# A change to a kernel

A Trainium2 kernel in raw Bass. Each change is traced through the code before it is run; then its result is given, and at the end why.

## The inputs

From the reference program:

~~~python
D_MODEL = 1024
BATCH = 1
SEQ = 256
DEPTH = 2
GRID_W = 64
CTX_LEN = 256
EPS = 1e-6
N_BRANCH = 4
BRANCH_W = 512
POOL_GROUPS = 4
POOL_GC = BRANCH_W // POOL_GROUPS
POOL_WINDOWS = (2, 4, 8, 16)
DIFF_HEADS = 4
DIFF_DH = 64
DIFF_DV = BRANCH_W // DIFF_HEADS
DIFF_QBLOCK = 128
ROPE_BASE = 10000.0
SGU_GROUPS = 4
SGU_GC = BRANCH_W // SGU_GROUPS
SGU_CHUNK = 128
NA_HEADS = 8
NA_DH = BRANCH_W // NA_HEADS
NA_WIN_R = 8
NA_WIN_C = 16
N_EXPERTS = 16
EC_CAPACITY = 2
D_EXPERT = 1024
COL_SIZES = (
    DIFF_HEADS * 2 * DIFF_DH,
    BRANCH_W,
    BRANCH_W,
    BRANCH_W,
    DIFF_HEADS * 2 * DIFF_DH,
    BRANCH_W,
    BRANCH_W,
    BRANCH_W,
    BRANCH_W,
    N_BRANCH * D_MODEL,
)
KV_COLS = sum(COL_SIZES[:4])
IN_COLS = sum(COL_SIZES)
kernel_name = "hybrid_gated_branch_dit_block"
_drawn_inputs = setup_inputs
def setup_inputs(seed: int = 0) -> dict:
    key = jax.random.key(seed)
    ks = jax.random.split(key, 24)
    nrm = lambda k, shape, s: jax.random.normal(k, shape, jnp.float32) * s
    D, L, E, F = D_MODEL, DEPTH, N_EXPERTS, D_EXPERT
    return {
        'x': nrm(ks[0], (BATCH, SEQ, D), 1.0),
        'c': nrm(ks[1], (BATCH, D), 1.0),
        'ctx': nrm(ks[2], (BATCH, CTX_LEN, D), 1.0),
        'c_ctx': nrm(ks[3], (D,), 1.0),
        'w_mod': nrm(ks[4], (L, D, 6 * D), 0.5 * D ** -0.5),
        'b_mod': nrm(ks[5], (L, 6 * D), 0.02),
        'norm1_g': 1.0 + nrm(ks[6], (L, D), 0.02),
        'norm2_g': 1.0 + nrm(ks[7], (L, D), 0.02),
        'w_in': nrm(ks[8], (L, D, IN_COLS), D ** -0.5),
        'pool_w': nrm(ks[9], (L, POOL_GROUPS, POOL_GC, POOL_GC), POOL_GC ** -0.5),
        'pool_scale': 1.0 + nrm(ks[10], (L, BRANCH_W), 0.1),
        'diff_lambda': nrm(ks[11], (L, 4, DIFF_DH), 0.1),
        'diff_subln_g': 1.0 + nrm(ks[12], (L, DIFF_DV), 0.02),
        'sgu_norm_g': 1.0 + nrm(ks[13], (L, BRANCH_W), 0.02),
        'sgu_w': nrm(ks[14], (L, SGU_GROUPS, SGU_CHUNK, SGU_CHUNK), SGU_CHUNK ** -0.5),
        'sgu_b': 1.0 + nrm(ks[15], (L, SGU_GROUPS, SGU_CHUNK), 0.1),
        'na_rpb': nrm(ks[16], (L, NA_HEADS, 2 * NA_WIN_R - 1, 2 * NA_WIN_C - 1), 0.1),
        'w_br': nrm(ks[17], (L, N_BRANCH, BRANCH_W, D), BRANCH_W ** -0.5),
        'w_out': nrm(ks[18], (L, D, D), D ** -0.5),
        'router_w': nrm(ks[19], (L, D, E), D ** -0.5),
        'moe_w1': nrm(ks[20], (L, E, D, F), D ** -0.5),
        'moe_w3': nrm(ks[21], (L, E, D, F), D ** -0.5),
        'moe_w2': nrm(ks[22], (L, E, F, D), F ** -0.5),
        'final_g': 1.0 + nrm(ks[23], (D,), 0.02),
    }
def setup_inputs(seed=0):
    import zlib
    import numpy as np
    out = dict(_drawn_inputs(seed))
    spreads = {}
    factors = {'norm1_g': 5.33,
     'norm2_g': 5.848,
     'diff_lambda': 3.451,
     'diff_subln_g': 8.0,
     'sgu_norm_g': 8.0,
     'sgu_b': 3.22,
     'na_rpb': 8.0,
     'final_g': 2.908}
    for name, (base, spread) in spreads.items():
        noise = np.random.default_rng([zlib.crc32(name.encode()), seed]).standard_normal(out[name].shape)
        drawn = base * np.exp(spread * noise) if base else spread * noise
        out[name] = __import__('jax').numpy.asarray(drawn.astype(out[name].dtype))
    for name, factor in factors.items():
        out[name] = (out[name] * factor).astype(out[name].dtype)
    return out
~~~

## The kernel

This version passes the check below. Parts that the changes do not touch are left out, as marked.

~~~python
import math
from contextlib import ExitStack
import numpy as np
import concourse.bass as bass
from concourse import mybir
D = 1024
T = 256
L = 2
GRID_W = 64
NBR = 4
E = 16
CAP = 2 * T // E
# ... lines 13 to 16 left out
KD = D // 128
MQ = 256
PQ = D // MQ
# ... lines 20 to 26 left out
GROUPS = [("su", "f", 3584), ("sv", "t", 4096), ("pz", "f", 3072), ("dk", "f", 0), ("dv", "t", 512),
          ("nk", "f", 1024), ("nv", "t", 1536), ("dq", "f", 2048), ("nq", "f", 2560)]
KV = ("dk", "dv", "nk", "nv")
# ... lines 30 to 35 left out
KV_CHUNKS = 4 * (1 + max(i for i, g in enumerate(GROUPS) if g[0] in KV))
# ... lines 37 to 81 left out
    def at(self, layer, count):
        return self.sem, sum(self.per_layer[:layer]) + count
def streams(l):
    return 2 if l < L - 1 else 1
def by_engine(units):
    n = {"act": 0, "dve": 0}
    for u in units:
        if "by" in u:
            n[u["by"]] += 1
            u["nth"] = n[u["by"]]
    return units, n
def w_units(l):
    units, later, nw, na, nt = [], [], 0, 0, 0
    for i, (name, kind, col) in enumerate(GROUPS):
        wide = name in KV or streams(l) == 2
        tiles = 4 if wide else 2
        for ch in range(4):
            q = 4 * i + ch
            if kind == "f":
                units.append(dict(kind="w", name=name, ch=ch, q=q, tokens=2 * T if wide else T, bank=nw % 4,
                                  by="act" if name == "su" or q % 2 else "dve"))
                nw += 1
            else:
                units.append(dict(kind="part", name=name, ch=ch, q=q, banks=[(nw + m) % 4 for m in range(tiles)]))
                if ch == 3:
                    for m in range(tiles):
                        nt += m < tiles - 1
                        units.append(dict(kind="tile", name=name, m=m, q=q, bank=(nw + m) % 4, last=m == tiles - 1,
                                          sums=nt, by="act" if name == "sv" or m % 2 else "dve"))
                    nw += tiles
            for u in later:
                units.append(dict(u, bank=4 + na % 3))
                na += 1
            later = []
            if name in ("dk", "dq") and ch % 2:
                later.append(dict(kind="rope", name=name, pair=ch // 2, by="dve"))
            if (name, ch) in POOL_AFTER:
                later.append(dict(kind="pool", name="pz", g=POOL_AFTER.index((name, ch)), by="act"))
            if name == "dk":
                later.append(dict(kind="f", name="su", g=ch, by="dve"))
    units += [dict(u, bank=4 + (na + n) % 3) for n, u in enumerate(later)]
    return by_engine(units)
def splits_here(u):
    return u["kind"] == "w" or (u["kind"] == "part" and u["ch"] < 3) or (u["kind"] == "tile" and u["last"])
def attention_blocks(l):
    return [(kind, s, qt, h) for kind in ("diff", "na") for s in range(streams(l)) for qt in range(2)
            for h in range(4)]
def attention_slots(l):
    return len(attention_blocks(l)) + 6
def tr_units(l):
    blocks = attention_blocks(l)
    nb = len(blocks)
    units = []
    for i in range(attention_slots(l)):
        if i >= 7 and (i - 7) % 4 == 0 and (i - 7) // 4 < nb // 8:
            units.append(dict(kind="o", g=(i - 7) // 4, by="act", slot=i))
        if 0 <= i - 1 < nb:
            units.append(dict(kind="p", b=i - 1, a=0, by="act", slot=i))
            if blocks[i - 1][0] == "na":
                units.append(dict(kind="p", b=i - 1, a=1, by="dve", slot=i))
    for t, u in enumerate(units):
        u["t"] = t
    return by_engine(units)
def summed_mods(l):
    return [(l, 3), (l, 4), (l, 2)] + ([(l + 1, 0), (l + 1, 1)] if l + 1 < L else [])
def late_mod(l):
    return [(l, 5)]
# ... lines 149 to 178 stand in the diff
    half, slots = NBR * KD // 2, attention_slots(l)
    steps = []
    for n in range(2 * half):
        u = dict(n=n, p=n // KD, v=n % KD, att=[])
        if n < half:
            u["att"] = list(range(n * slots // half, (n + 1) * slots // half))
        steps.append(u)
    return steps
def unit_events(u):
    events = [("gates", 0), ("gates", 1), ("proj", None)]
    n, k, order = len(u["att"]), len(events), []
    for i, e in enumerate(events):
        order.append(e)
        order += [("att", u["att"][j]) for j in range(n) if (j + 1) * k // n - 1 == i]
    return order
def paired(v, k):
    return v.rearrange("t (j p r) -> t j r p", p=128, r=4)[:, k // 4, k % 4, :]
def build(nc, A, out):
    f32, f32r = mybir.dt.float32, mybir.dt.float32r
    ACT = mybir.ActivationFunctionType
    ALU = mybir.AluOpType
    AX = mybir.AxisListType
    ds = bass.ds
    ctx = ExitStack()
    with ctx:
        def sb(name, shape, dt=f32, where=ctx):
            return where.enter_context(nc.sbuf_tensor(name, shape, dt))
        def signal(name, *per_layer):
            return Signal(ctx.enter_context(nc.semaphore(name)), list(per_layer))
        def counter(name):
            return ctx.enter_context(nc.semaphore(name))
        ring_par = sb("ring_par", [128, 8192])
        ring = ring_par[:, 0:NSLOT * 1024].rearrange("p (a b) -> p a b", a=NSLOT)
        par = ring_par[:, NSLOT * 1024:NSLOT * 1024 + P_ALL]
        with ExitStack() as rounded:
            x_work_r = sb("x_work_r", [128, 4 * D + 9 * 512], f32r, rounded)
            arena_r = sb("arena_r", [128, 8, 2048], f32r, rounded)
            nab_r = sb("nab_r", [128, 8 * 6 * GRID_W], f32r, rounded)
        x_work = sb("x_work", [128, 4 * D + 9 * 512])
        x = x_work[:, 0:4 * D].rearrange("p (a b) -> p a b", a=4)
        work = x_work[:, 4 * D:].rearrange("p (a b) -> p a b", a=9)
        arena = sb("arena", [128, 8, 2048])
        nab_all = sb("nab", [128, 8 * 6 * GRID_W])
        cst = sb("cst", [128, C_ALL])
        stay = sb("stay", [128, S_ALL])
        bm = sb("bm", [128, 2, MQ])
        small = sb("small", [128, 256])
        cond = sb("cond", [128, KD, 32])
        ones_of = sb("ones_of", [128, 2, 32])
        modp = sb("modp", [128, 2, MQ])
        modA = sb("modA", [128, 2, 2, KD])
        modB = sb("modB", [128, 2, 2, KD])
        rwm = sb("rwm", [128, 2, KD * E + E])
        rconst = sb("rconst", [128, 4, 2 * E])
        lgt = sb("lgt", [128, 4, E])
        lgT = sb("lgT", [128, 128])
        shT = sb("shT", [128, 128])
        selp = sb("selp", [128, 256])
        rex = sb("rex", [128, 4, E])
        aff = sb("aff", [128, 2, 2, E])
        msk = sb("msk", [128, 2, 2 * E])
        place = sb("place", [128, 2, 2, E])
        with ExitStack() as mixers:
            wr = sb("wr", [128, 2, 2, 1024], f32r, mixers)
            hTr = sb("hTr", [128, 2, KD, 2 * T], f32r, mixers)
        with ExitStack() as moe:
            e_wr = sb("e_wr", [128, 2, 2048], f32, moe)
            e_h = sb("e_h", [128, 4, 2048], f32, moe)
        PS = ctx.enter_context(nc.psum_tensor("PS", [128, 8, 512], f32))
        def query_tiles(v):
            return v.rearrange("p (q c) -> p q c", c=128)
        def tiles_turned(v):
            return query_tiles(v)[:, :, ::-1]
        def unit_of(i, n=1):
            return arena[:, i:i + n, :].rearrange("p a b -> p (a b)")
        region = {nm: unit_of(i).rearrange("p (a b) -> p a b", a=4)
                  for nm, i in (("pz", 0), ("dq", 1), ("su", 2), ("nq", 3), ("sv", 3), ("dk", 4), ("nk", 5),
                                ("dv", 6), ("nv", 7))}
        branches = unit_of(0, 4).rearrange("p (i k t) -> p i k t", i=NBR, k=4)
        nab = nab_all[:, :].rearrange("p (h n) -> p h n", h=8)
        split_hi = {2: 4, 1: 5, 3: 4}
        br_hi_of = [{i: arena_r[:, u, :].rearrange("p (k t) -> p k t", k=4) for i, u in split_hi.items()},
                    {2: arena_r[:, 0, :].rearrange("p (k t) -> p k t", k=4)[:, :, T:],
                     1: arena_r[:, 1, :].rearrange("p (k t) -> p k t", k=4)[:, :, T:],
                     3: x_work_r[:, 4 * D + 4 * 512:4 * D + 6 * 512].rearrange("p (k t) -> p k t", k=4)}]
        br_lo_of = {i: arena_r[:, i, :].rearrange("p (k t) -> p k t", k=4) for i in split_hi}
        wbr_early = arena_r[:, 6, :].rearrange("p (a b c) -> p a b c", a=2, b=2)
        wbr_late = nab_r[:, 0:2048].rearrange("p (a b c) -> p a b c", a=2, b=2)
        x_flat = x[:, :, :].rearrange("p a b -> p (a b)")
        mT = [x_flat[:, :].rearrange("p (k t) -> p k t", k=KD),
              unit_of(2, 2).rearrange("p (k t) -> p k t", k=KD)[:, :, T:]]
        by_stream = hTr[:, :, :, :].rearrange("p a k t -> p (a k t)").rearrange("p (s a k t) -> p s a k t", s=2, a=2, k=KD)
        def tokens_of(l, part, k, t0, t1):
            if l == 0:
                return hTr[:, part, k, t0:t1]
            if t1 - t0 > T:
                return by_stream[:, :, part, k, :]
            return by_stream[:, t0 // T, part, k, t0 % T:t0 % T + t1 - t0]
        def stream_of(l, part, ks, s):
            return hTr[:, part, ks, s * T:(s + 1) * T] if l == 0 else by_stream[:, s, part, ks, :]
        g1b = unit_of(6).rearrange("p (a b) -> p a b", a=2)
        htmp = unit_of(6).rearrange("p (a b) -> p a b", a=4)
        g2r = unit_of(7)[:, 0:D]
        xn = work[:, 0:8, :].rearrange("p (m a) b -> p m (a b)", m=4)
        xT = xn
        def at_tile(m):
            return (m + 2) % 4
        sq_junk = nab_all[:, 2048:3072]
        espace = [unit_of(0, 2), unit_of(2, 2), unit_of(4, 2), e_wr[:, :, :].rearrange("p a b -> p (a b)"),
                  e_h[:, 0:2, :].rearrange("p a b -> p (a b)"), e_h[:, 2:4, :].rearrange("p a b -> p (a b)")]
        xspace = [ring_par[:, 0:4096], ring_par[:, 4096:8192], x_work[:, 2 * D:2 * D + 4096]]
        xsT = unit_of(6)[:, 0:1024].rearrange("p (a b) -> p a b", a=KD)
        hid = unit_of(6)[:, 1024:2048]
        sil = unit_of(7)[:, 1024:2048]
        toks = sil
        hidT = nab_all[:, 0:1024].rearrange("p (a b) -> p a b", a=KD)
        ysb = nab_all[:, 1024:2048]
        late_w = nab_all[:, 0:2048].rearrange("p (a b) -> p a b", a=2)
# ... lines 297 to 304 stand in the diff
            return work[:, first:first + 2, :].rearrange("p a b -> p (a b)")
        combT = nab_all[:, 2048:2304].rearrange("p (a b) -> p a b", a=2)
        selg = nab_all[:, 2560:2816].rearrange("p (a b) -> p a b", a=2)
        afR = unit_of(6)[0:32, 256:768].rearrange("p (a b) -> p a b", a=2)
        top = unit_of(6)[0:32, 768:800]
        fin_out = unit_of(0, 1)
        fin_gain = e_wr[:, 0, 0:D]
        ident = cst[:, C_ID:C_ID + 128]
        cosT, sinT = cst[:, C_COS:C_COS + T], cst[:, C_SIN:C_SIN + T]
        iota1 = cst[:, C_IOTA:C_IOTA + CAP]
        ss, ms, rstd = small[:, 0:4], small[:, 4:8], small[:, 8:12]
        half = small[:, 12:16]
        nmx = small[:, 16:20].rearrange("p (a b) -> p a b", a=2)
        rs = small[:, 20:24].rearrange("p (a b) -> p a b", a=2)
        rr = small[:, 24:32].rearrange("p (a b) -> p a b", a=4)
        lam = small[:, 32:40]
        subg = small[:, 40:41]
        oss, oms, orstd = small[:, 44:48], small[:, 48:52], small[:, 52:56]
        vst = small[:, 56:80].rearrange("p (a b) -> p a b", a=4)
        vmv = small[:, 80:88].rearrange("p (a b) -> p a b", a=4)
        vms, vrstd = small[:, 88:92], small[:, 92:96]
        rmx, rsum, rinv = small[:, 128:132], small[:, 132:136], small[:, 136:140]
        p_t = work[:, 0:4, :].rearrange("p (a b) c -> p a b c", a=2)
        at = work[:, 4:6, :]
        on = work[:, 6, :]
        sgt = work[:, 7:9, :]
        mix_tmp = lambda c: unit_of(7)[:, 512 * (c % 4):512 * (c % 4) + 512]
        NT = [2 * streams(l) for l in range(L)]
        norms = [(0, 0, 2), (0, 1, streams(0)), (1, 0, 2), (1, 1, streams(1)), (2, 0, 1)]
        loaded = [counter(f"slot_loaded{i}") for i in range(NSLOT)]
        late_loaded = [counter(f"late_loaded{i}") for i in range(KD - NSLOT)]
        e_loaded = [counter(f"expert_loaded{i}") for i in range(ESLOT)]
        e_freed = [counter(f"expert_freed{i}") for i in range(ESLOT)]
        extra_loaded = [counter(f"extra_loaded{i}") for i in range(max(EXTRA))]
        last_loaded = [counter(f"last_loaded{i}") for i in range(4)]
        extra_used = counter("extra_used")
        consts_loaded = counter("consts_loaded")
        x_loaded = counter("x_loaded")
        par_loaded = [counter(f"par_loaded{l}") for l in range(L)]
        bias_loaded = counter("bias_loaded")
        gate_bias_loaded = [counter(f"gate_bias_loaded{l}") for l in range(L)]
        bias_masked = signal("bias_masked", 1, 1)
        half_ready = counter("half_ready")
        cond_ready = counter("cond_ready")
        MOD0 = 2
        SUMMED = [len(summed_mods(l)) for l in range(L)]
        MODS = [SUMMED[l] + len(late_mod(l)) for l in range(L)]
        MS = [MOD0 + MODS[0], MODS[1]]
        BY_Q, BY_N = [list(v) for v in zip(*[chunk_plan(l) for l in range(L)])]
        PLAN_Q, PLAN_N = [list(v) for v in zip(*[sum_plan(l) for l in range(L)])]
        mod_step = signal("mod_step", KD * (MOD0 + 1), KD)
        mod_taken = signal("mod_taken", *[KD * n for n in SUMMED])
        mod_total = signal("mod_total", *SUMMED)
        def first_summed(l):
            return MOD0 if l == 0 else 0
        def step_of(l, n, k):
            return KD * (n if l == 0 and n < MOD0 else first_summed(l)) + k + 1
        mod_part = signal("mod_part", *MS)
        mod_cols = signal("mod_cols", 3, 1)
        scale_cols = counter("scale_cols")
        mod_ready = signal("mod_ready", 3, 1)
        MODULATED = [(0, 1), (0, 3), (0, 2), (1, 1)]
        NGD = [32 * streams(l) for l in range(L)]
        gate_store = nc.dram_tensor("gate_store", (L, 2, 2, PQ, MQ), f32).ap()
# ... lines 369 to 378 left out
        NN = [2 * n for _, _, n in norms]
        sq_done = signal("sq_done", *NN)
        mean_done = signal("mean_done", norms[0][2], 0, norms[2][2], 0, 2)
        rstd_done = signal("rstd_done", *[n for _, _, n in norms[:4]], 2)
# ... lines 383 to 393 left out
        aux_sum = signal("aux_sum", *[sum(u["kind"] in AUX for u in us) for us, _ in WU])
        tile_sum = signal("tile_sum", *[max(u.get("sums", 0) for u in us) for us, _ in WU])
        w_act = signal("w_act", *[n["act"] for _, n in WU])
        w_dve = signal("w_dve", *[n["dve"] for _, n in WU])
        dve_step = counter("dve_step")
# ... lines 399 to 413 left out
        tr_made = signal("tr_made", *[len(u) for u, _ in TU])
        at_act = signal("at_act", *[n["act"] for _, n in TU])
        at_dve = signal("at_dve", *[n["dve"] for _, n in TU])
# ... lines 417 to 504 left out
        def in_pieces(l, s):
            return sum(n == s for _, n in EARLY_LOADS[l]) * (PIECES - 1)
# ... lines 507 to 542 left out
        def mod_of(l, n):
# ... lines 544 to 547 left out
            return (summed_mods(l) + late_mod(l))[n]
# ... lines 549 to 579 left out
        def _(sync):
# ... lines 581 to 584 left out
            def load_items(lo, hi):
                for n in range(lo, hi):
                    kind, l, idx, _ = items[n]
# ... lines 588 to 590 left out
                    if kind == "mod":
                        ml, part = mod_of(l, idx // KD)
                        src = w_mod_v[ml, :, idx % KD, part * D:(part + 1) * D]
# ... lines 594 to 605 left out
            def load_late(l):
                sync.wait_ge(*projs.at(l, NM))
                ml, part = mod_of(l, MS[l] - 1)
                for k in range(NSLOT, KD):
                    sync.dma_start(late_w[:, k - NSLOT, :],
                                   w_mod_v[ml, :, k, part * D:(part + 1) * D]).then_inc(late_loaded[k - NSLOT], 16)
# ... lines 612 to 631 left out
            for n, (kind, l, idx, _) in enumerate(items):
                if kind == "chunk" and idx == NW + 3:
                    gates_out[n] = (l, first_summed(l) + summed_mods(l).index((l, 2)))
                if kind == "chunk" and idx == NW + HALF + 7:
                    gates_back[n] = (l, first_summed(l) + summed_mods(l).index((l, 2)))
# ... lines 637 to 645 left out
            for l in range(L):
# ... lines 647 to 652 left out
                def load_slot(i, n, first, pieces=1, c=0):
                    _, s, turn = e_place(l, n, first)
                    width = 4 * D // pieces
# ... lines 656 to 661 left out
                    elif first and turn == 0:
                        sync.wait_ge(*(projs.at(l, 3 * KD), m_lo.at(l, KD), pv.at(l, NB[l]), mix_sum.at(l, 2 * NT[l]),
                                       mix_sum.at(l, 2 * NT[l]), chunk_sum.at(l, KV_CHUNKS))[s])
# ... lines 665 to 667 left out
                def load_extra(n, pieces=1, c=0):
                    e = n - ESLOT
                    width = 4 * D // pieces
# ... lines 671 to 679 left out
                def load_last():
                    for g0 in range(0, G, 2):
                        for hh in range(2):
                            for g in (g0, g0 + 1):
                                n = 5 * G + g
                                _, s, turn = e_place(l, n, False)
# ... lines 686 to 702 left out
                done_early = [n for _, n in early]
# ... lines 704 to 721 left out
                    load_slot(NP[l] - 1, n, False)
                load_last()
                sync.wait_ge(extra_used, sum(EXTRA[:l + 1]))
            sync.wait_ge(e_freed[3], freed_before(L, 3))
            sync.dma_start(fin_gain, A["final_g"]).then_inc(consts_loaded, 16)
            out_v = out.rearrange("o (m p) d -> p (o m) d", p=128)
            for m in range(2):
                sync.wait_ge(fin_act, m + 1)
                sync.wait_ge(fin_dve, m + 1)
                sync.dma_start(out_v[:, m, :], fin_out[:, m * D:(m + 1) * D]).then_inc(out_stored, 16)
            sync.wait_ge(out_stored, 32)
        @block.tensor
        def _(pe):
            def mm(o, a, b, first, last):
                return nc.tensor.matmul(o, a, b, start=first, stop=last)
            def take(key):
                slot, use = item_at[key]
                pe.wait_ge(loaded[slot], 16 * (use + 1))
                return ring[:, slot, :]
            def three(o, wh, wl, ah, al, first, last, weights_move):
                if weights_move:
                    mm(o, ah, wh, first, False)
                    mm(o, ah, wl, False, False)
                    return mm(o, al, wh, False, last)
                mm(o, wh, ah, first, False)
                mm(o, wh, al, False, False)
                return mm(o, wl, ah, False, last)
            def mod_post(l, n):
                part = mod_of(l, n)[1]
                if part % 3 == 2:
                    return
                pe.wait_ge(*mod_part.at(l, n + 1))
                col = 256 + 32 * (part // 3) + 16 * (part % 3)
                turned = PS[:, 7, col:col + 16].rearrange("p (j c s) -> p c j s", j=PQ, c=2)
                for c in range(2):
                    half_row = modp[:, n % 2, c::2] if part > 2 else modp[:, n % 2, c * 128:(c + 1) * 128]
                    i = mm(turned[:, c, :, :], half_row, cst[:, C_SELC:C_SELC + 8], True, True)
                if l == 0 and n == 0:
                    i.then_inc(scale_cols, 1)
                elif part % 3 == 1 or (l == 0 and n < MOD0):
                    i.then_inc(mod_cols.sem, 1)
            def mod_chunk(l, n, k):
                if ("mod", l, KD * n + k) in item_at:
                    w = take(("mod", l, KD * n + k))
                else:
                    pe.wait_ge(late_loaded[k - NSLOT], 16 * (l + 1))
                    w = late_w[:, k - NSLOT, :]
                if k == 0 and n:
                    pe.wait_ge(*mod_part.at(l, n))
                mod_products(l, n, cond[:, k, :], w, k == 0, k == KD - 1).then_inc(mod_step.sem, 1)
            def mod_products(l, n, stationary, w, first, last):
                o = PS[:, mod_bank(l, n), 0:MQ]
                by_fours = w.rearrange("q (a p b c) -> q a b p c", a=2, b=2, c=2)
                for j in range(PQ):
                    if mod_of(l, n)[1] in (3, 4):
                        dst = o[32 * j:32 * j + 32, :].rearrange("q (p c) -> q p c", c=2)
                        src = by_fours[:, j // 2, j % 2, :, :]
                    else:
                        dst, src = o[32 * j:32 * j + 32, :], w[:, j * MQ:(j + 1) * MQ]
                    i = nc.tensor.matmul(dst, stationary, src, start=first, stop=last,
                                         tile_position=(0, 32 * j), skip_group_check=True)
                return i
            def mod_sum(l, a):
                n = first_summed(l) + a
                pe.wait_ge(*mod_taken.at(l, KD * (a + 1)))
                if n:
                    pe.wait_ge(*mod_part.at(l, n))
                ns = mod_streams(l, a)
                for s in range(ns):
                    i = mod_products(l, n, ones_of[:, s, :], weighted(l, a, s), s == 0, s == ns - 1)
                i.then_inc(mod_total.sem, 1)
            def mod_work(l, plan, u):
                sums, turns, _ = plan[l]
                if u in turns:
                    mod_post(l, first_summed(l) + turns[u])
                if u in sums:
                    mod_sum(l, sums[u])
            def transposes(l, banks):
                for s, kp in banks:
                    pe.wait_ge(*xn_ready.at(2 * l, 1 + max(tile_order(2 * l).index(2 * s + j) for j in range(2))))
                    for kk in range(2):
                        for j in range(2):
                            k = 2 * kp + kk
                            i = nc.tensor.transpose(PS[:, 4 * s + kp, kk * T + j * 128:kk * T + (j + 1) * 128],
                                                    xn[:, at_tile(2 * s + j), k * 128:(k + 1) * 128], ident)
                    i.then_inc(xt_ready.sem, 1)
            pe.wait_ge(consts_loaded, 32)
            pe.wait_ge(cond_ready, 2)
            pe.wait_ge(half_ready, 4)
            def keep_warm(n, bank):
                for _ in range(n):
                    mm(PS[:, bank, 0:128], ident, ident, True, True)
            for k in range(KD):
                mod_chunk(0, 0, k)
                if k > 2:
                    transposes(0, tr_banks(0)[k - 3:k - 2])
            mod_chunk(0, 1, 0)
            mod_post(0, 0)
            for k in range(1, KD):
                keep_warm(2, 5)
                mod_chunk(0, 1, k)
            transposes(0, tr_banks(0)[5:6])
            mod_post(0, 1)
            keep_warm(4, 6)
            pe.wait_ge(*mod_ready.at(0, 1))
            for l in range(L):
                NS = streams(l)
                tok = NS * T
                transposes(l, tr_banks(l)[6:] if l == 0 else tr_banks(l)[:4])
                units, counts = WU[l]
                held = {}
                def free(bank):
                    if bank in held:
                        o = held[bank]
                        pe.wait_ge(*own(o, w_act, w_dve).at(l, o["nth"]))
                def first_chunks(*us):
                    pe.wait_ge(*tmp_act.at(0, 1))
                    keep_warm(8, 0)
                    for c, kp in ((0, 0), (0, 1), (1, 0), (0, 2), (1, 1), (0, 3), (1, 2), (1, 3)):
                        if kp == 0:
                            pe.wait_ge(*w_lo.at(0, c + 1))
                        if c == 0:
                            pe.wait_ge(*h_lo.at(0, 2 * kp + 2))
                        for k in (2 * kp, 2 * kp + 1):
                            i = three(PS[:, us[c]["bank"], 0:us[c]["tokens"]], wr[:, c, 0, k * 128:(k + 1) * 128],
                                      wr[:, c, 1, k * 128:(k + 1) * 128], hTr[:, 0, k, 0:us[c]["tokens"]],
                                      hTr[:, 1, k, 0:us[c]["tokens"]], k == 0, k == KD - 1, False)
                        if kp == 3:
                            i.then_inc(chunk_sum.sem, 1)
                        if (c, kp) == (0, 0):
                            keep_warm(4, 4)
                for u in units:
                    if u["kind"] == "tile":
                        held[u["bank"]] = u
# ... lines 856 to 1020 left out
                pe.wait_ge(*mod_ready.at(l, 3 if l == 0 else 1))
# ... lines 1022 to 1064 left out
                def keep_busy(n):
                    for _ in range(n):
# ... lines 1067 to 1149 left out
                def expert(i, first, last, w, between=None):
# ... lines 1151 to 1153 left out
                    for j in range(2):
# ... lines 1155 to 1157 left out
                        for two in range(0, G, 2):
# ... lines 1159 to 1164 left out
                            for kk in range(4):
# ... lines 1166 to 1168 left out
                                for h in range(2):
                                    for g in (two, two + 1):
                                        extra, s, _ = e_place(l, n + g, first)
                                        space = espace[s] if extra is None else xspace[extra]
                                        for st in range(NS):
                                            r = st * W + g * CAP
                                            ins = nc.tensor.matmul(
                                                PS[r:r + CAP, bank + h, :], src[:, k, r:r + CAP],
                                                space[:, kk * D + h * 512:kk * D + (h + 1) * 512],
# ... lines 1178 to 1183 left out
                    extra, s, _ = e_place(l, n - 1, first)
# ... lines 1185 to 1234 left out
        def _(act):
# ... lines 1236 to 1261 left out
            def part_high(l, t):
# ... lines 1263 to 1266 left out
                    s, kp, _ = mod_pairs(l)[t]
# ... lines 1268 to 1282 left out
            def modulate(l, upto):
                act.wait_ge(*mod_ready.at(*MODULATED[l]))
# ... lines 1285 to 1302 left out
            for l in range(L):
# ... lines 1304 to 1314 left out
                for u in units:
# ... lines 1316 to 1329 left out
                    if u["kind"] == "tile":
                        act.wait_ge(*(chunk_sum.at(l, u["q"] + 1) if u["last"] else tile_sum.at(l, u["sums"])))
# ... lines 1332 to 1347 left out
                def attention(i_):
                    for u in tr:
                        if u["slot"] == i_ and u["kind"] == "o":
                            _, s, qt, _ = blocks[4 * u["g"]]
# ... lines 1352 to 1362 left out
                    elif (i_ - 5) % 4 == 0 and 0 <= g < NG[l]:
                        _, s, qt, _ = blocks[4 * g]
# ... lines 1365 to 1506 left out
            for m in range(2):
                act.wait_ge(*rstd_done.at(4, m + 1))
                act.wait_ge(fin_scaled, m + 1)
                o_ = fin_out[:, m * D:m * D + 512]
                nc.scalar.activation(o_, o_, ACT.Copy, scale=rstd[:, m:m + 1]).then_inc(fin_act, 1)
        @block.gpsimd
        def _(pool):
# ... lines 1514 to 1518 left out
            def load_bias(l):
                pool.dma_start(nab_all[:, :], A["na_rpb"][l]).then_inc(bias_loaded, 16)
# ... lines 1521 to 1528 left out
            def norm_roots(nn, n_streams):
                for s in range(n_streams):
                    pool.wait_ge(*sq_done.at(nn, 2 * s + 2))
                    c = norm_pair(nn, s)
                    inverse_root(ss[:, c], ms[:, c], rstd[:, c], 2, 1.0 / D, rstd_done.sem)
# ... lines 1534 to 1540 left out
            for l in range(L):
# ... lines 1542 to 1549 left out
                if l == 0:
                    roots(2 * l, 0, 1)
                    slot0, _ = item_at["chunk", 0, 0]
# ... lines 1553 to 1564 left out
                inverse_root(vmv[:, 0:2 * NS, 1], vms, vrstd, 2 * NS, 1.0, v_rstd.sem)
                n = last_of(WU[l][0], "pz", "w")
                pool.wait_ge(*w_act.at(l, n["act"]))
                pool.wait_ge(*w_dve.at(l, n["dve"]))
                pool.wait_ge(consts_loaded, 48)
                PW = T + 16
                za, zb = (work[:, 2 * i_:2 * i_ + 2, :].rearrange("p a b -> p (a b)")[:, 0:2 * PW].rearrange(
                    "p (s t) -> p s t", s=2) for i_ in (0, 1))
                for g, w in enumerate(POOL_W):
                    z = region["pz"][:, g, 0:tok].rearrange("p (s t) -> p s t", s=NS)
                    step(pool.memset(za[:, 0:NS, 0:8], 0.0))
                    step(pool.memset(za[:, 0:NS, T + 8:PW], 0.0))
                    step(pool.tensor_copy(za[:, 0:NS, 8:8 + T], z))
                    cur, nxt, n, span = za, zb, PW, 1
                    while span < w:
                        n -= span
                        step(pool.tensor_tensor(nxt[:, 0:NS, 0:n], cur[:, 0:NS, 0:n], cur[:, 0:NS, span:span + n],
                                                ALU.add))
                        cur, nxt, span = nxt, cur, 2 * span
                    c0 = 8 - w // 2
                    step(pool.tensor_scalar(nxt[:, 0:NS, 8:T - 8], cur[:, 0:NS, c0 + 8:c0 + T - 8], 1.0 / w, None, ALU.mult))
                    for e in range(2):
                        cnt = cst[:, C_CNT + g * 16 + 8 * e:C_CNT + g * 16 + 8 * e + 8].unsqueeze(1).broadcast_to([128, NS, 8])
                        o = e * (T - 8)
                        step(pool.tensor_tensor(nxt[:, 0:NS, o:o + 8], cur[:, 0:NS, c0 + o:c0 + o + 8], cnt, ALU.mult))
                    pool.tensor_tensor(z, nxt[:, 0:NS, 0:T], z, ALU.subtract).then_inc(pooled.sem, 1)
                    pool.wait_ge(*pooled.at(l, g + 1))
                pool.wait_ge(*mod_total.at(l, 3))
                load_bias(l)
                pool.wait_ge(bias_loaded, 16 * (l + 1))
                tb = nab[:, :, :].rearrange("p h (i c) -> p (h i) c", c=GRID_W)
                for h in range(8):
                    th = tb[:, 6 * h:6 * h + 6, :]
                    ins = pool.tensor_tensor(th, th, cst[:, C_MASK:C_MASK + GRID_W].unsqueeze(1).broadcast_to([128, 6, GRID_W]),
                                             ALU.add)
                ins.then_inc(bias_masked.sem, 1)
                for g in range(NG[l] // 2):
                    pool.wait_ge(*o_mean.at(l, g + 1))
                    pool.tensor_tensor(orstd, oms, half, ALU.pow).then_inc(o_rstd.sem, 1)
                for c in POOL_ADDS[l]:
                    m, h = c // 2, c % 2
                    pool.wait_ge(*mix_gated.at(l, c + 1))
                    xs_ = x[:, m, h * 512:(h + 1) * 512]
                    pool.tensor_tensor(xs_, xs_, mix_tmp(c), ALU.add).then_inc(mix_x_pool.sem, 1)
                norm_roots(2 * l + 1, NS)
            for m in range(2):
                pool.wait_ge(*mean_done.at(4, m + 1))
                pool.tensor_tensor(rstd[:, m:m + 1], ms[:, m:m + 1], half[:, 0:1], ALU.pow).then_inc(rstd_done.sem, 1)
        @block.vector
        def _(dve):
            steps = [0]
            def step(ins):
                steps[0] += 1
                ins.then_inc(dve_step, 1)
                dve.wait_ge(dve_step, steps[0])
            def low(l, j):
                if j >= NC_ALL:
                    return
                slot, _ = item_at["chunk", l, j]
                dve.wait_ge(*w_hi.at(l, j + 1))
                nc.vector.tensor_tensor(wr[:, j % 2, 1, :], ring[:, slot, :], wr[:, j % 2, 0, :].bitcast(f32),
                                        ALU.subtract).then_inc(w_lo.sem, 1)
            def accumulate(l, a, k):
# ... lines 1628 to 1635 stand in the diff
                    dve.wait_ge(*mod_taken.at(l, KD * a + k))
                for s in range(mod_streams(l, a)):
                    o, c = weighted(l, a, s), cond[:, k, s:s + 1]
                    if k == 0:
                        i = nc.vector.tensor_scalar(o, ring[:, slot, :], c, None, ALU.mult)
                    else:
                        i = nc.vector.scalar_tensor_tensor(out=o, in0=ring[:, slot, :], scalar=c, in1=o,
                                                           op0=ALU.mult, op1=ALU.add)
                i.then_inc(mod_taken.sem, 1)
            def mod_work(l, plan, u):
                sums, _, cols = plan[l]
                if u in sums:
                    mod_out(l, first_summed(l) + sums[u])
                if u in cols:
                    ml, part = summed_mods(l)[cols[u]]
                    mod_columns(l, ml, part // 3, (2 if part > 2 else 3) if l == 0 else 1)
            def mod_out(l, n):
                part = mod_of(l, n)[1]
                if first_summed(l) <= n < MS[l] - 1:
                    dve.wait_ge(*mod_total.at(l, n - first_summed(l) + 1))
                else:
                    dve.wait_ge(*mod_step.at(l, step_of(l, n, KD - 1)))
                if l == 0 and n == MS[l] - 2:
                    dve.wait_ge(*gate_stored.at(l, 16 * NGS[l]))
                if part % 3 < 2:
                    nc.vector.tensor_copy(modp[:, n % 2, :], PS[:, mod_bank(l, n), 0:MQ]).then_inc(mod_part.sem, 1)
                    return
                dve.wait_ge(gate_bias_loaded[l], 16)
                nc.vector.tensor_tensor(modp[:, n % 2, :], PS[:, mod_bank(l, n), 0:MQ], bm[:, part // 3, :], ALU.add)\
                    .then_inc(mod_part.sem, 1)
            def turned_columns(norm, a):
                c = 256 + 32 * norm + 16 * a
                return PS[:, 7, c:c + 16].rearrange("p (k s) -> p s k", s=2)
            def scale_columns(ml, norm):
                g0 = (S_N1 if norm == 0 else S_N2) + KD * ml
                b = S_B + KD * (4 * ml + 2 * norm + 1)
                step(nc.vector.scalar_tensor_tensor(out=modA[:, norm, :, :], in0=turned_columns(norm, 1), scalar=1.0,
                                                    in1=stay[:, b:b + KD].unsqueeze(1).broadcast_to([128, 2, KD]),
                                                    op0=ALU.add, op1=ALU.add))
                for s in range(2):
                    step(nc.vector.tensor_tensor(modA[:, norm, s, :], modA[:, norm, s, :], stay[:, g0:g0 + KD], ALU.mult))
            def shift_columns(ml, norm):
                b = S_B + KD * (4 * ml + 2 * norm)
                nc.vector.tensor_tensor(modB[:, norm, :, :], turned_columns(norm, 0),
                                        stay[:, b:b + KD].unsqueeze(1).broadcast_to([128, 2, KD]), ALU.add)\
                    .then_inc(mod_ready.sem, 1)
            def mod_columns(l, ml, norm, sec):
                dve.wait_ge(*mod_cols.at(l, sec))
                scale_columns(ml, norm)
                shift_columns(ml, norm)
            def mean_square(nn, s):
                dve.wait_ge(*sq_done.at(nn, 2 * s + 2))
                c = norm_pair(nn, s)
                nc.vector.tensor_scalar(ms[:, c], ss[:, c], 1.0 / D, EPS, ALU.mult, ALU.add).then_inc(mean_done.sem, 1)
            def normalise(nn, s, which=(0, 1)):
                dve.wait_ge(*rstd_done.at(nn, s + 1))
                for j in which:
                    m = tile_order(nn)[2 * s + j]
                    nc.vector.tensor_scalar(xn[:, at_tile(m), :], x[:, m, :], rstd[:, m:m + 1], None, ALU.mult)\
                        .then_inc(xn_ready.sem, 1)
            def part_low(l, t):
                    s, kp, _ = mod_pairs(l)[t]
                    dve.wait_ge(*h_hi.at(l, t + 1))
# ... lines 1699 to 1714 left out
            def modulate(l, upto):
                dve.wait_ge(*mod_ready.at(*MODULATED[l]))
# ... lines 1717 to 1759 left out
            for l in range(L):
# ... lines 1761 to 1788 left out
                for u in units:
# ... lines 1790 to 1797 left out
                    if u.get("by") == "dve":
                        bank = PS[:, u["bank"], :]
                        if u["kind"] == "rope":
                            dve.wait_ge(*aux_sum.at(l, n_aux))
                            two = region[u["name"]][:, 2 * u["pair"]:2 * u["pair"] + 2, 0:T]
                            turned = work[:, 4, :].rearrange("p (a b) -> p a b", a=2)
# ... lines 1804 to 1808 left out
                        elif u["kind"] == "f":
# ... lines 1810 to 1812 left out
                            t_ = work[:, 5, 0:tok]
# ... lines 1814 to 1820 left out
                        else:
                            if u["kind"] == "tile":
                                dve.wait_ge(*(chunk_sum.at(l, u["q"] + 1) if u["last"] else tile_sum.at(l, u["sums"])))
# ... lines 1824 to 1914 left out
                def projection_low(n):
                    if n >= NM:
                        return
                    slot, _ = item_at["br", l, n]
# ... lines 1919 to 1973 left out
                dve.wait_ge(*mod_ready.at(*MODULATED[2 + l]))
# ... lines 1975 to 2130 left out
            for m in range(2):
                nc.vector.tensor_tensor(fin_out[:, m * D:m * D + 512], x[:, m, 0:512], fin_gain[:, 0:512], ALU.mult)\
                    .then_inc(fin_scaled, 1)
                dve.wait_ge(*sq_done.at(4, m + 1))
                nc.vector.tensor_scalar(ms[:, m:m + 1], ss[:, m:m + 1], 1.0 / D, EPS, ALU.mult, ALU.add)\
                    .then_inc(mean_done.sem, 1)
            for m in range(2):
                dve.wait_ge(*rstd_done.at(4, m + 1))
                nc.vector.scalar_tensor_tensor(out=fin_out[:, m * D + 512:(m + 1) * D], in0=x[:, m, 512:1024],
                                               scalar=rstd[:, m:m + 1], in1=fin_gain[:, 512:1024], op0=ALU.mult,
                                               op1=ALU.mult).then_inc(fin_dve, 1)
def input_blocks(w):
    rows = w.reshape(L, KD, 128, -1).transpose(0, 2, 1, 3)
    blocks = np.empty((L, NW + NBR * KD, 128, KD * 128), np.float32)
    for q in range(NW):
        _, form, c = GROUPS[q // 4]
# ... lines 2147 to 2152 left out
    for n in range(NBR * KD):
        c = GATE_COL + MERGE_ORDER[n // KD] * D + n % KD * 128
# ... lines 2155 to 2165 left out
def layout(inputs):
    a = {k: np.ascontiguousarray(np.asarray(v)) for k, v in inputs.items()}
    cols = lambda v, n: np.ascontiguousarray(v.reshape(n, 128).T)
# ... lines 2169 to 2172 left out
    for l in range(L):
# ... lines 2174 to 2178 left out
        par[l, :, P_PSC:P_PSC + 4] = cols(a["pool_scale"][l], 4)
        par[l, :, P_SUBG:P_SUBG + 1] = cols(a["diff_subln_g"][l], 1)
        par[l, :, P_SGUG:P_SGUG + 4] = cols(a["sgu_norm_g"][l], 4)
        stay[:, S_N1 + KD * l:S_N1 + KD * (l + 1)] = cols(a["norm1_g"][l], KD)
        stay[:, S_N2 + KD * l:S_N2 + KD * (l + 1)] = fours(a["norm2_g"][l])
        for n, part in enumerate((0, 1, 3, 4)):
            b = S_B + KD * (4 * l + n)
            v = a["b_mod"][l, part * D:(part + 1) * D]
            stay[:, b:b + KD] = fours(v) if part > 2 else cols(v, KD)
    gate_bias = np.zeros((L, 128, 2, MQ), np.float32)
    for n, part in enumerate((2, 5)):
        v = a["b_mod"][:, part * D:(part + 1) * D].reshape(L, PQ, MQ)
        for s in range(2):
            gate_bias[:, s::32, n, :] = v
    stay[:, S_C:S_C + KD] = cols(a["c"][0], KD)
    stay[:, S_C + KD:S_C + 2 * KD] = cols(a["c_ctx"], KD)
    d = {n: a[n] for n in ("x", "ctx", "w_mod", "w_out", "moe_w1", "moe_w3", "moe_w2")}
    d.update(w_in=input_blocks(a["w_in"]), w_br=branch_blocks(a["w_br"]), na_rpb=position_bias(a["na_rpb"]))
    d.update(par=par, stay=stay, cst=shape_constants(), gate_bias=gate_bias, final_g=np.ascontiguousarray(wide(a["final_g"])))
    return d
def kernel(**inputs):
# ... lines 2200 to 2205 left out
    out = nc.dram_tensor("out", (1, T, D), mybir.dt.float32, kind="ExternalOutput").ap()
# ... lines 2207 to 2209 left out
~~~

## The check

Each version is built for the chip and then run in the instruction-level simulator with its race detector on. The run must end, and the outputs must be finite and agree with the reference within bounds. A version can fail by a data race, a semaphore race, a deadlock, NaN or inf, wrong values, a read of memory that it has not written, or a refusal by the build. The simulator fills memory that was never written with NaN and refuses most reads of bytes that still belong to an earlier tile.

## Change 1, to the kernel above

~~~diff
--- before.py
+++ after.py
@@ -149,30 +149,33 @@
 def chunk_plan(l):
     by_q, by_n = {}, {}
     if l == 0:
-        for a in range(3):
-            for k in range(KD):
-                by_q[1 + 10 * a + k] = [(a, k)]
+        todo = [(a, k) for a in range(2) for k in range(KD)]
+        for q in range(1, KV_CHUNKS // 2):
+            if todo:
+                by_q[q] = [todo.pop(0) for _ in range(min(1 + q % 2, len(todo)))]
+        for k in range(KD):
+            by_q[21 + k] = [(2, k)]
         todo = [(a, k) for a in (3, 4) for k in range(KD)]
         for n in range(NBR * KD // 2, NBR * KD):
             by_n[n] = [todo.pop(0) for _ in range(min(1 + n % 2, len(todo)))]
     else:
         todo = [(a, k) for a in range(3) for k in range(KD)]
-        for q in range(KV_CHUNKS - 16, KV_CHUNKS):
-            by_q[q] = [todo.pop(0) for _ in range(1 + q % 2)]
+        for q in range(KV_CHUNKS - 16, KV_CHUNKS - 2):
+            by_q[q] = [todo.pop(0) for _ in range(1 if 12 < q < 17 else 2)]
         assert not todo
     return by_q, by_n
 def sum_plan(l):
-    parts, plan = summed_mods(l), []
+    parts, plan, wait = summed_mods(l), [], 2 + l
     for at_ in chunk_plan(l):
         sums, turns, cols = {}, {}, {}
         for u, chunks in at_.items():
             for a, k in chunks:
                 if k == KD - 1:
-                    sums[u + 2] = a
+                    sums[u + wait] = a
                     if parts[a][1] % 3 < 2:
-                        turns[u + 4] = a
+                        turns[u + wait + 2] = a
                     if parts[a][1] % 3 == 1:
-                        cols[u + 5] = a
+                        cols[u + wait + 3] = a
         plan.append((sums, turns, cols))
     return plan
 def merge_steps(l):
@@ -297,8 +300,10 @@
         def weighted(l, a, s):
             if l:
                 return nab_all[:, a * D:(a + 1) * D]
-            if a < 3:
+            if a in (0, 2):
                 return nab_all[:, s * D:(s + 1) * D]
+            if a == 1:
+                return nab_all[:, 2 * D:3 * D] if s == 0 else work[:, 6:8, :].rearrange("p a b -> p (a b)")
             if a == 4 and s == 1:
                 return nab_all[:, 2 * D:3 * D]
             first = 2 * s if a == 3 else 4
@@ -1628,8 +1633,8 @@
                 key = ("mod", l, KD * (first_summed(l) + a) + k)
                 slot, use = item_at[key]
                 dve.wait_ge(loaded[slot], 16 * (use + 1))
-                if l == 0 and k == 0 and a in (1, 2):
-                    dve.wait_ge(*mod_total.at(l, a))
+                if l == 0 and k == 0 and a == 2:
+                    dve.wait_ge(*mod_total.at(l, 1))
                 if l == 0 and k == 0 and a > 2:
                     dve.wait_ge(*pv.at(l, NB[l]))
                 if k:
~~~

### Trace

1. The diff, hunk by hunk.
 - `chunk_plan(0)`: parts a=0 and a=1 are packed into early chunks; a=2 stays at 21 + k. `chunk_plan(1)`: same 24 items in fewer chunks. Touches `BY_Q`, ring slots, `mod_taken`.
 - `sum_plan`: offsets become `wait`, `wait + 2`, `wait + 3` with `wait = 2 + l`. Touches the PE sums, the transposed columns in bank 7 and the DVE copies.
 - `weighted`: layer 0, a=1 goes to `nab_all[:, 2*D:3*D]` (s=0) and `work[:, 6:8, :]` (s=1).
 - `accumulate`: for layer 0, the k=0 wait on `mod_total` stays only for a=2, with count 1.

2. Layer 0 plan by hand. KV_CHUNKS is 28 (`nv` has index 6), so q runs 1 to 13 with two items at odd q. q1: (0,0),(0,1); q2: (0,2); q5: (0,6),(0,7); q6: (1,0); q9: (1,4),(1,5); q11: (1,7), where `min` cuts to one. All 16 are placed. a=2 uses 21 to 28. Hence sums {7:0, 13:1, 30:2}, turns {9:0, 15:1}, cols {16:1}. The merge plan keeps wait 2, so sums 23 and 28 there do not move.

3. Layer 1 plan. q runs 12 to 25: q12 two, q13 to q16 one each, q17 to q25 two each: 2 + 4 + 18 = 24, so `assert not todo` holds and no pop meets an empty list. a=0 ends at 17, a=1 at 21, a=2 at 25. With wait 3: sums {20:0, 24:1, 28:2}, turns {22:0, 26:1}, cols {27:1}.

4. Are `mod_taken` counts still met? Items remain in (a, k) order, one increment per item. `dve.wait_ge(*mod_taken.at(l, KD * a + k))` for (1,3) asks 11, and 11 precede it. The PE asks 8, 16, 24. Closed.

5. Is a=1 overwriting data in use, now that its wait is gone? a=0 occupies `nab_all[0:2048]`; a=1 occupies 2048:3072 and `work` 6, 7. These are disjoint, so (1,0) at q6 need not wait for the sum at 7. a=2 reuses 0:2048, last read by sum 0, and waits `mod_total.at(l, 1)`. At q21 that is long met, and the PE reaches it at u=7. Closed by that kept wait.

6. `nab_all[2048:3072]` is also `sq_junk`. Can a square still be writing? The DVE forms `xn` only after `rstd_done`; Pool produces that after `sq_done.at(nn, 2 * s + 2)`. For both streams the squares of the first norm are therefore complete before the DVE's first chunk. The bias DMA overwrites `nab_all` only after `mod_total.at(l, 3)`, which follows sum 1 on the PE; the Trainium skill states that MATMULs start and complete in program order. Closed on both sides.

7. `work[:, 6:8, :]` is also slot 3 of `xn`/`xT`, tile m=1. Is it still read at q6? PE transposes read it and signal `xt_ready`. The DVE's `part_low` waits `h_hi.at(l, t + 1)`; its body is left out. Chunk 0 cannot finish without `h_lo.at(0, 2 * kp + 2)` up to 8, so all eight low halves are issued on the DVE before it can reach work that depends on later chunks. The DVE write at q6 comes after them. The ACT bodies are left out; `h_hi` is the printed handover.

8. Other tenants of `work` 6 and 7 during layer 0's projections: Pool's `za`, `zb` use rows 0 to 3; rope uses 4; `t_` uses 5. `on` and `sgt` are row 6 and rows 7, 8. Their names and `merge_steps` place them in attention and gates, after unit 35, while sum 1 reads at u=13. Their write lines are left out, but a value derived from later PE products follows sum 1 in PE order. No printed line writes those rows earlier.

9. Is the new operand legal and written? k=0 uses `tensor_scalar` to fill all 1024 columns, then k=1 to 7 add in place. The moving operand is [128, 1024] contiguous float32 in SBUF, the form the old `work[:, first:first + 2, :]` return has, and `by_fours` splits it evenly. The data is defined and in bounds.

10. Ring pressure. `ring_par` holds 8192 columns and `late_w` holds two of KD − NSLOT, so NSLOT is at least 6. If each chunk is followed by its mods, the worst span with a DVE lookahead of two chunks is two mods, chunk q+1, two mods, chunk q+2: six items, which fits. The item builder is left out, so this rests on that order; no printed constant pins the old positions.

11. Bank 7, layer 0. The transposed columns lie at 256 onwards of `PS[:, 7]`; `mod_bank` is left out, but projections use banks 0 to 3 and aux units 4 to 6, so 7 is its likely bank here. Sum 1 at u=13 waits `mod_part`, after the DVE copy of sum 0. Turn 15 waits the next `mod_part`. Sum 2 at u=30 waits 24 of `mod_taken`, given by the DVE at q28, after its column reads at 16. Ordered.

12. Bank 7, layer 1. The DVE's columns are at 27, but `mod_taken` reaches 24 already at q25 and `mod_part` was raised at 24. What orders sum 2 at u=28 after those reads? The Trainium skill states that two engines in one bank and quadrant collide even at disjoint columns, so an order is needed. Neither wait in `mod_sum` gives it now.

13. Another order may exist. `nv` is q24 to q27 with four tiles over all four banks; chunk 28 takes the bank of tile m=0, which is `by="dve"`. `free(bank)` makes the PE wait for that DVE copy. If the DVE runs `mod_work` for 27 with the part unit at ch 3, before the tiles, chunk 28 follows the column reads and so does a sum placed after it. If it runs at the last tile, m=0's increment comes earlier and does not cover it. `low(l, 28)` probably falls at unit 26, since `first_chunks` needs two lows before chunk 0 ends, so it does not help. The calling lines are left out on both engines.

14. With wait 2 the sum would land at 27, where no tile bank has to be freed; `wait = 2 + l` moves it to the first chunk that has such a wait. That placement fits the covering order in step 13, without proving it.

15. Weighing. Counts, buffers and data hold. The riskiest new access of layer 0 is `work[:, 6:8, :]`, covered by `h_hi` and the `h_lo` need of chunk 0. The open risk is PE sum 2 of layer 1 against the DVE column reads in bank 7, possible rather than shown, and plausibly closed by `free(bank)` on tile m=0. A failure, if any, would be a PSUM race there. The forecast is a pass with moderate confidence.

Verdict before the run: it passes the check (chance of passing: 66 in 100).

### Result

The version failed with a data race.

~~~text
PsumBankConflict: PSUM bank conflict (core 0): DVE READ(PS) and the earlier PE WRITE(PS) both use PSUM bank 7, partitions 0-31, and nothing orders them: the earlier instruction is PE instruction #5350 and engine DVE is only synchronized with PE instructions through #5349.
Prior Instruction I-6078 :  PE Matmult wait:S[mod_part]>=10 out=[dt.float32@PS_set+3584:[[4096, 32], [1, 256]]] in=[dt.float32@nab_set+2048:[[3072, 128], [1, 256]], dt.float32@ones_of_set:[[64, 128], [1, 32]]] start_tensor_calc=True stop_tensor_calc=True tile_size=(128, 32) tile_position=(0, 0) 
Current Instruction I-12605 : DVE TensorScalarPtr wait:S[mod_cols]>=4 out=[dt.float32@modA_set+16:[[32, 128], [1, 16]]] in=[dt.float32@PS_set+3888:[[4096, 128], [1, 2], [2, 8]], 1, dt.float32@stay_set+104:[[112, 128], [0, 2], [1, 8]]] op0=AluOpType.add reverse0=False op1=AluOpType.add reverse1=False apply_transpose=False is_tensor_scalar_addr=False is_scalar_tensor_tensor=True is_tensor_tensor_scan=False negate_second_output=False  update:S[dve_step]++1
~~~

## Trying a fix

Step 12 found this fault: `mod_part` >= 10 is sum 2 of layer 1 (8 + 2), writing bank 7 at 3584; the DVE read at 3888, behind `mod_cols` >= 4, is its column read. `mod_sum` must wait for that read's `mod_ready`.

~~~diff
--- before.py
+++ after.py
@@ -790,4 +790,6 @@
                 n = first_summed(l) + a
                 pe.wait_ge(*mod_taken.at(l, KD * (a + 1)))
+                if l and a == 2:
+                    pe.wait_ge(*mod_ready.at(l, 1))
                 if n:
                     pe.wait_ge(*mod_part.at(l, n))
~~~

`shift_columns` raises `mod_ready` to 4 after both bank 7 reads, so sum 2 follows them. A deadlock is the new risk. The message has the DVE needing PE instructions only through #5349 before this read, and only `dve_step` waits follow, so nothing behind sum 2 is needed. Layer 0 keeps its order through `mod_taken`. What remains is a fault hidden behind this one, in left-out lines. Chance of passing: 88 in 100.

The patched version passed the check.

The pass confirms that layer 1's PE sum 2 needed an order after DVE's two column reads, and that waiting for `mod_ready` at 4 ends without deadlock; it was not run on a chip. The wait cures the fault and keeps the whole packed plan. It holds that sum, and what follows it on the PE, until both column reads are done.

## Why change 1 failed

Two engines in one PSUM bank and quadrant need an order even at disjoint columns; this is the rule on the Trainium skill's PSUM page. In the passing kernel the last a=2 item fell at q27, the unit of the columns, and its sum at 29, so the wait for `mod_taken`, or a wait that chunk 28 brings, likely covered the reads; the call order is not printed. By the same page an overlap raises `PSUM_COLLISION` and can return wrong data to the reader, with fewer wrong elements for a small read, so on a chip some of the columns read may be wrong when the two overlap (not run).

The trace in hindsight. Step 12 found the right pair and the missing order: "Neither wait in `mod_sum` gives it now." Steps 14 and 15 then talked it away. Step 13 rightly made the order depend on whether DVE reads the columns before tile m=0 and whether the sum comes after chunk 28's `free(bank)`; neither placement is printed, and the first run shows that the two did not both hold. Step 14 argued that `wait = 2 + l` "fits the covering order", which reads intent from an offset and proves nothing.

The comparison that step 12 did not make is between the old and the new place of a=2's last item: with `1 + q % 2` over q12 to q27 it shared its unit with `cols`, and now it falls at q25, two units before. Step 15 then called the risk "plausibly closed". The patched version closes it with one printed wait instead.

The recounted plans of steps 2 and 3 stand. Step 11's guess that the sums use bank 7 is confirmed for layer 1's sum 2 by the first run.

To carry over. When a schedule moves the last producer item earlier than another engine's reads of a shared PSUM bank, check whether that item's semaphore was the order between those reads and the next write. If it was, name another chain of waits that orders them; where both accesses touch the same quadrant, the order is needed even if the columns are disjoint.
